# A change to a kernel

A Trainium2 kernel in raw Bass. Each change is traced through the code before it is run; then its result is given, and at the end why.

## The inputs

From the reference program:

~~~python
D_MODEL = 1024
BATCH = 1
SEQ = 256
DEPTH = 1
CHUNK = 64
MIX_WIDTH = D_MODEL
ATT_WIDTH = D_MODEL // 2
HD = 64
N_Q = ATT_WIDTH // HD
N_KV = 2
GROUP = N_Q // N_KV
ML_WIDTH = MIX_WIDTH - ATT_WIDTH
ML_H = 4
ML_D = ML_WIDTH // ML_H
CONV_W = 4
ROPE_THETA = 10000.0
ATT_Q_W = N_Q * HD
ATT_KV_W = N_KV * HD
IN_SIZES = (ATT_Q_W, ATT_KV_W, ATT_KV_W, ML_WIDTH, ML_WIDTH, ML_WIDTH, ML_WIDTH, ML_H, ML_H)
IN_WIDTH = ATT_Q_W + 2 * ATT_KV_W + 4 * ML_WIDTH + 2 * ML_H
N_MEM = 256
MEM_HEADS = 4
MEM_HD = D_MODEL // MEM_HEADS
N_EXPERTS = 32
TOP_K = 4
D_FF = D_MODEL
SWIGLU_LIMIT = 7.0
SWIGLU_ALPHA = 1.702
MOE_BLOCK = 256
DEEPNORM_ALPHA = (2.0 * DEPTH) ** 0.25
DEEPNORM_BETA = (8.0 * DEPTH) ** -0.25
LN_EPS = 1e-5
kernel_name = 'hybrid_swa_mlstm_moe_encoder_layer'
_drawn_inputs = setup_inputs
def setup_inputs(seed: int = 0) -> dict:
    key = jax.random.key(seed)
    ks = iter(jax.random.split(key, 32))
    nrm = lambda shape: jax.random.normal(next(ks), shape, jnp.float32)
    L = DEPTH
    beta = DEEPNORM_BETA
    col_scale = np.concatenate([
        np.ones(ATT_Q_W + ATT_KV_W), np.full(ATT_KV_W, beta),
        np.ones(2 * ML_WIDTH), np.full(ML_WIDTH, beta), np.ones(ML_WIDTH + 2 * ML_H)]).astype(np.float32)
    return {
        'x': nrm((BATCH, SEQ, D_MODEL)),
        'mem': nrm((BATCH, N_MEM, D_MODEL)),
        'w_in': nrm((L, D_MODEL, IN_WIDTH)) * (D_MODEL ** -0.5) * jnp.asarray(col_scale),
        'conv_w': nrm((L, CONV_W, 2 * ML_WIDTH)) * (CONV_W ** -0.5),
        'conv_b': 0.02 * nrm((L, 2 * ML_WIDTH)),
        'attn_sinks': 0.5 * nrm((L, N_Q)),
        'b_igate': 0.1 * nrm((L, ML_H)),
        'b_fgate': jnp.linspace(3.0, 6.0, ML_H)[None, :] + 0.1 * nrm((L, ML_H)),
        'mlstm_norm_w': 1.0 + 0.02 * nrm((L, ML_WIDTH)),
        'w_out': nrm((L, MIX_WIDTH, D_MODEL)) * (MIX_WIDTH ** -0.5) * beta,
        'ln1_g': 1.0 + 0.02 * nrm((L, D_MODEL)),
        'ln1_b': 0.02 * nrm((L, D_MODEL)),
        'w_cq': nrm((L, D_MODEL, D_MODEL)) * (D_MODEL ** -0.5),
        'w_ck': nrm((L, D_MODEL, D_MODEL)) * (D_MODEL ** -0.5),
        'w_cv': nrm((L, D_MODEL, D_MODEL)) * (D_MODEL ** -0.5) * beta,
        'w_co': nrm((L, D_MODEL, D_MODEL)) * (D_MODEL ** -0.5) * beta,
        'ln2_g': 1.0 + 0.02 * nrm((L, D_MODEL)),
        'ln2_b': 0.02 * nrm((L, D_MODEL)),
        'w_router': nrm((L, D_MODEL, N_EXPERTS)) * (D_MODEL ** -0.5),
        'b_router': 0.01 * nrm((L, N_EXPERTS)),
        'w_gu': nrm((L, N_EXPERTS, D_MODEL, 2 * D_FF)) * (D_MODEL ** -0.5) * beta,
        'b_gu': 0.02 * nrm((L, N_EXPERTS, 2 * D_FF)),
        'w_down': nrm((L, N_EXPERTS, D_FF, D_MODEL)) * (D_FF ** -0.5) * beta,
        'b_down': 0.02 * nrm((L, N_EXPERTS, D_MODEL)),
        'ln3_g': 1.0 + 0.02 * nrm((L, D_MODEL)),
        'ln3_b': 0.02 * nrm((L, D_MODEL)),
    }
def setup_inputs(seed=0):
    import zlib
    import numpy as np
    out = dict(_drawn_inputs(seed))
    spreads = {}
    factors = {'conv_b': 8.0,
     'attn_sinks': 56.068,
     'b_igate': 64.0,
     'mlstm_norm_w': 23.522,
     'b_router': 7.414,
     'b_gu': 8.0,
     'b_down': 6.277,
     'ln3_g': 8.03,
     'ln3_b': 7.986}
    for name, (base, spread) in spreads.items():
        noise = np.random.default_rng([zlib.crc32(name.encode()), seed]).standard_normal(out[name].shape)
        drawn = base * np.exp(spread * noise) if base else spread * noise
        out[name] = __import__('jax').numpy.asarray(drawn.astype(out[name].dtype))
    for name, factor in factors.items():
        out[name] = (out[name] * factor).astype(out[name].dtype)
    return out
~~~

## The kernel

This version passes the check below. Parts that the changes do not touch are left out, as marked.

~~~python
from contextlib import ExitStack
import concourse.bass as bass
from concourse import mybir
F32 = mybir.dt.float32
BF16 = mybir.dt.bfloat16
I32 = mybir.dt.int32
U32 = mybir.dt.uint32
ALU = mybir.AluOpType
ACT = mybir.ActivationFunctionType
AX_X = mybir.AxisListType.X
P = 128
D = 1024
SEQ = 256
TT = SEQ // P
# ... lines 15 to 27 left out
N_EXP = 32
TOP_K = 4
# ... lines 30 to 41 left out
SLOTS = 32
GROUPS = P // SLOTS
Q = D // GROUPS
MAX_PASSES = N_EXP + (SEQ * TOP_K) // (SLOTS + 1) + 2
EXP_CHUNKS = 6
UNROLL = 2
LOOPS = N_EXP // UNROLL
# ... lines 49 to 55 left out
HEAVY_AT = RANK_AT.index(UNROLL)
# ... lines 57 to 61 left out
L_ID, L_IOTA, L_KEYROW, L_RANK, L_THR, L_KEY, L_E, L_SEL, L_AID, L_W = 0, 128, 192, 224, 256, 264, 265, 266, 268, 396
L_STRICT = L_W
ROWS = 3 * 8
L_EVEN = L_STRICT + P
def front_slot(piece):
    n = PIECES.index(piece)
    return n % FRONT_SLOTS, n // FRONT_SLOTS + (n % FRONT_SLOTS > 0)
def layer_program(nc, x, memT, x_kv, w_mq, w_in, conv_p, early, early_par, late, w_out, ln_p, ln2_cols, w_cq, w_ck, w_cv, w_co,
                  w_router, b_router, w_gu, b_gu, w_down, b_down, out):
    with ExitStack() as ctx:
        def sb(name, shape, dt=F32):
            return ctx.enter_context(nc.sbuf_tensor(name, shape, dt))
        def sem(name):
            return ctx.enter_context(nc.semaphore(name))
        ring = sb("ring", [P, RING * SLOT])
        res = sb("res", [P, TT, D])
        late_c = sb("late_c", [P, L_W])
        route_c = sb("route_c", [P, 4 * P])
        brow = sb("brow", [P, N_EXP])
        convp = sb("convp", [P, 8, CONV_W + 1])
        bgu3 = sb("bgu3", [P, 2 * D_FF], BF16)
        sm = sb("sm", [P, 400])
        wk = sb("wk", [P, 3424])
        psum = [ctx.enter_context(nc.psum_tensor(f"bank{i}", [P, 512], F32)) for i in range(8)]
        def slot_words(i):
            return ring[:, i * SLOT:(i + 1) * SLOT]
        half = SLOT // 2
        S6, S7, S8, S9, S10, S11 = (slot_words(i) for i in range(6, 12))
        memV = S8[:, 0:half].rearrange("p (t n) -> p t n", t=2)
        ebuf = S8[:, half:SLOT]
        memK = S9[:, 0:half].rearrange("p (k t) -> p k t", k=KT)
        memT_sb = S9[:, half:SLOT].rearrange("p (k t) -> p k t", k=KT)
        qbuf = S10[:, 0:half]
        early_c = S10[:, half:half + E_W]
        head = ring[:, RING * SLOT - KT * HEAD_W:].rearrange("p (k n) -> p k n", k=KT)
        xk, kv_w = head[:, :, 0:SEQ], head[:, :, SEQ:HEAD_W]
        tT = S11[:, 0:half].rearrange("p (k t) -> p k t", k=KT)
        lnp = S11[:, half:SLOT]
# ... lines 100 to 105 stand in the diff
        cqT = qbuf.rearrange("p (m t) -> p m t", m=8)
        decay = ebuf[:, 0:1536].rearrange("p (b h t) -> p b h t", b=3, h=ML_H)
        av = ebuf[:, 1536:2048].rearrange("p (c d) -> p c d", c=4)
        cPT = ebuf.rearrange("p (m h t) -> p m h t", m=2, h=MEM_H)
        cP = S10[:, half:SLOT].rearrange("p (h t m) -> p h t m", h=MEM_H, t=TT)
        sigq = S6[:, 0:2048].rearrange("p (m t) -> p m t", m=8)
        prob = S6[:, 0:2048].rearrange("p (t h k) -> p t h k", t=TT, h=N_Q)
        probT = S6[:, 2048:4096].rearrange("p (t h q) -> p t h q", t=TT, h=N_Q)
        row_parts = S6[0:ROWS, 2048:2560].bitcast(BF16).rearrange("p (t h s) -> p t h s", t=TT, h=ML_H)
        value_parts = S6[:, 2560:2572].bitcast(BF16)
        rest = S6[:, 2576:2592].rearrange("p (i c) -> p i c", i=2)
        ident_b, ones_b = S6[:, 2592:2656].bitcast(BF16), S6[:, 2656:2720].bitcast(BF16)
        row_mask = S6[0:ROWS, 2720:2728]
        qrot = S6[:, 3072:4096].rearrange("p (m t) -> p m t", m=4)
        masked = S6[:, 3072:4096].rearrange("p (t h s) -> p t h s", t=TT, h=ML_H)
        mkT = S7[:, 0:1024].rearrange("p (m t) -> p m t", m=4)
        mv1 = S7[:, 1024:2056].rearrange("p (t h d) -> p t h d", t=TT, h=ML_H)
        sigo = S7[:, 2056:3080].rearrange("p (t n) -> p t n", t=TT)
        akT = S7[:, 3080:3080 + CHUNK + SEQ]
        akrot = S7[:, 3400:3400 + SEQ]
        tri = early_c[:, E_TRI:E_TRI + P]
        cosT, sinT = early_c[:, E_COS:E_COS + SEQ], early_c[:, E_SIN:E_SIN + SEQ]
        negm, posm = early_c[:, E_NEG:E_NEG + P], early_c[:, E_POS:E_POS + P]
        sinks, bgate, normw = (early_c[:, E_PAR:E_PAR + 8], early_c[:, E_PAR + 8:E_PAR + 16],
                               early_c[:, E_PAR + 16:E_PAR + 16 + ML_W])
        ident = late_c[:, L_ID:L_ID + P]
        scaled_ident = late_c[:, L_AID:L_AID + P]
        first_sel = late_c[:, L_SEL:L_SEL + 1]
        ones, strict = route_c[:, 0:P], route_c[:, P:2 * P]
        router_w = route_c[:, 2 * P:4 * P].rearrange("p (k e) -> p k e", k=KT)
        bdown3 = route_c[:, 0:4 * P].bitcast(BF16)
        iota = late_c[:, L_IOTA:L_IOTA + SLOTS]
        key_row = late_c[:, L_KEYROW:L_KEYROW + N_EXP]
        rank_at = late_c[:, L_RANK:L_RANK + N_EXP]
        thresholds = late_c[:, L_THR:L_THR + SEQ // SLOTS]
        key_col = late_c[:, L_KEY:L_KEY + 1]
        e_col = late_c[:, L_E:L_E + 1]
        cv_t1, cv_t2, cv_t4 = (s.rearrange("p (k n) -> p k n", k=KT // 2) for s in (S6[:, 0:half], S6[:, half:SLOT], S7[:, 0:half]))
        cv_s1, cv_s2, cv_s3, cv_s4 = (S7[:, half + 512 * i:half + 512 * i + 512].rearrange("p (k t) -> p k t", k=KT // 2) for i in range(4))
        stage5, stage6, stage7, stage3 = (S7[:, half + 512 * i:half + 512 * i + 512] for i in range(4))
        stage4 = S7[:, 0:512]
# ... lines 147 to 199 left out
        ysb = wk[:, 2176:2688]
# ... lines 201 to 204 left out
        own_count, keys, beaten, placed, pos_row, earlier, npass_row, npass_own = (wk[:, 512 + 32 * i:544 + 32 * i] for i in range(8))
# ... lines 206 to 214 left out
        first, last = wk[:, 2960:2961], wk[:, 2961:2962]
# ... lines 216 to 257 left out
        unit_landed = [sem(f"unit_landed{i}") for i in range(UNROLL * UNITS_PER_EXPERT)]
# ... lines 259 to 297 left out
        hot_ready, hotg_ready, gath_done, xg_ready = sem("hot_ready"), sem("hotg_ready"), sem("gath_done"), sem("xg_ready")
        gcl_ready, sgm_ready, act_ready = sem("gcl_ready"), sem("sgm_ready"), sem("act_ready")
        scT_done, scT_ready, aT_done, aT_ready = sem("scT_done"), sem("scT_ready"), sem("aT_done"), sem("aT_ready")
        y_ready, scattered = sem("y_ready"), sem("scattered")
# ... lines 302 to 306 left out
        y_low = sem("y_low")
# ... lines 308 to 351 left out
        def _(sp):
# ... lines 353 to 379 left out
            for n in range(UNROLL * EXP_CHUNKS):
# ... lines 381 to 415 left out
            def load_later(e0, ending=False):
                passes_till = [sp.value_load(cum_i[0:1, bass.ds(e0 + (u - UNROLL), 1)], min_val=1, max_val=MAX_PASSES) for u in range(UNROLL)]
                experts = [sp.value_load(eid_i[0:1, bass.ds(e0 + u, 1)], min_val=0, max_val=N_EXP - 1) for u in range(UNROLL)]
                for u in range(UNROLL):
                    for i in range(UNITS_PER_EXPERT):
                        if ending and u == UNROLL - 1 and i > 0:
# ... lines 422 to 436 left out
            used_by_first = sp.value_load(npass_i[0:1, 0:1], min_val=1, max_val=SEQ // SLOTS)
            sp.wait_ge(order_ready, 2)
            third = sp.value_load(eid_i[0:1, UNROLL:UNROLL + 1], min_val=0, max_val=N_EXP - 1)
# ... lines 440 to 442 left out
            used_by_second = sp.value_load(cum_i[0:1, 1:2], min_val=1, max_val=MAX_PASSES)
            fourth = sp.value_load(eid_i[0:1, UNROLL + 1:UNROLL + 2], min_val=0, max_val=N_EXP - 1)
            for i in range(UNITS_PER_EXPERT):
                load_in_pieces(fourth, 1, i, used_by_second)
            with sp.Fori(2, LOOPS - 1) as it:
                load_later(it * UNROLL)
            load_later((LOOPS - 1) * UNROLL, ending=True)
            sp.wait_ge(chunk_used[0], sp.value_load(cum_i[0:1, N_EXP - UNROLL:N_EXP - UNROLL + 1], min_val=1, max_val=MAX_PASSES))
# ... lines 451 to 461 left out
        def _(pool):
# ... lines 463 to 492 left out
            nc.gpsimd.memset(scatT, 0.0).then_inc(scT_ready, 1)
# ... lines 494 to 527 left out
        def _(pe):
# ... lines 529 to 789 left out
            def add_rows(t, d):
                mm(psum[2 * t + d][:], scaled_ident, res[:, t, d * 512:(d + 1) * 512], start=False, stop=False, skip_group_check=True)
# ... lines 792 to 816 left out
            pe.wait_ge(co_added, 8)
            close_unit("x2T1", transpose_half(1, 1, b[1]))
            pe.wait_ge(low_taken, 1)
            router(1, 0, lg)
            wait_taken(pe, "x2T1")
            close_unit("logit", router(1, 1, lg))
            mm(psum[5][:], ident, lnp[:, D + 512:2 * D], start=True, stop=False)
            pe.wait_ge(spread_ready, 1)
            pe.wait_ge(centred, 2)
            mm(psum[5][:], rstd_diag, res[:, 1, 512:D], start=False, stop=True).then_inc(high_ready, 1)
            pe.wait_ge(normed, TT + 1)
            pe.wait_ge(sel_ready, 1)
            mm(psum[4][:, 0:32], strict, selm[:, 0, :], start=True, stop=True)
            mm(psum[4][:, 32:64], ones, selm[:, 0, :], start=True, stop=False)
            mm(psum[4][:, 32:64], strict, selm[:, 1, :], start=False, stop=True).then_inc(rank_ready, 1)
            for t in range(TT):
                ins = mm(psum[7][:, 32:64], ones, selm[:, t, :], start=t == 0, stop=t == 1)
            ins.then_inc(rank_ready, 1)
            pe.wait_ge(scT_ready, 1)
            open_sum(0, 0)
            def strip(bank, g):
                return psum[bank][SLOTS * g:SLOTS * g + SLOTS, :]
            def gather(first=False):
                for t in range(TT):
                    if first and t == 1:
                        pe.wait_ge(x2_ready, 1)
                        pe.wait_ge(high_taken, 1)
                    for g in range(GROUPS):
                        ins = mm(strip(6, g)[:, 0:Q], hot[:, t, :], res[:, t, Q * g:Q * g + Q],
                                 start=t == 0, stop=t == 1, skip_group_check=True)
                ins.then_inc(gath_done, 1)
            def transpose_gathered():
                for b in range(2):
                    ins = nc.tensor.transpose(psum[5][:, b * P:(b + 1) * P], xrows.rearrange("p (q b) -> p b q", b=2)[:, b, :], ident)
                ins.then_inc(xgT_done, 1)
            def scatter():
                for t in range(TT):
                    for d in range(2):
# ... lines 855 to 861 stand in the diff
            wait_taken(pe, "logit")
            sel = osel.to_broadcast([P, SLOTS])
            def half_columns(cols, g):
                return cols.rearrange("p (h n) -> p h n", h=2)[:, :, Q * g:Q * g + Q]
            def hidden(bank, g):
                return strip(bank, g).rearrange("p (h n) -> p h n", h=2)
            def open_hidden(bank):
                for g in range(GROUPS):
                    mm(hidden(bank, g), sel, half_columns(bgu3[:], g), start=True, stop=False, skip_group_check=True)
            def gate_and_up(bank, rows, words, c):
                w = words.rearrange("p (j n) -> p j n", j=2)
                for kk in range(2):
                    for g in range(GROUPS):
                        ins = mm(hidden(bank, g), rows[:, kk, c, :], half_columns(w[:, kk, :], g), start=False, stop=2 * c + kk == KT - 1,
                                 skip_group_check=True)
                return ins
            def transpose_gates(j):
                pe.wait_ge(hotg_ready, j + 1)
                for t in range(TT):
                    ins = nc.tensor.transpose(psum[7][:, t * P:(t + 1) * P], hotg[:, t].rearrange("p f s -> p (f s)"), ident)
                ins.then_inc(scT_done, 1)
            def transpose_act(j):
                pe.wait_ge(act_ready, j + 1)
                for b in range(2):
                    ins = nc.tensor.transpose(psum[4][:, b * P:(b + 1) * P], act.rearrange("p (q b) -> p b q", b=2)[:, b, :], ident)
                ins.then_inc(aT_done, 1)
            def open_rows():
                for d in range(2):
                    ins = mm(strip(7, 2 * d), sel, bdown3[:, 512 * d:512 * d + 512], start=True, stop=False, skip_group_check=True)
                ins.then_inc(bias_used, 1)
            def down(words, g, d):
                wd = words.rearrange("p (g b n) -> p g b n", g=GROUPS, b=2)
                for b in range(2):
                    ins = mm(strip(7, 2 * d + b), actT[:, b, g, :], wd[:, g, b, :], start=g == 0 and b == 1, stop=g == GROUPS - 1,
                             skip_group_check=True)
                if d == 0 and g == GROUPS - 1:
                    ins.then_inc(chunk_used[4], 1)
                return ins
# ... lines 900 to 913 left out
            passes = pe.alloc_register("passes")
            pe.reg_mov(passes, 0)
            pe.wait_ge(order_ready, 1)
            passes_of_first = pe.value_load(npass_i[0:1, 0:1], min_val=1, max_val=SEQ // SLOTS)
# ... lines 918 to 920 left out
            def expert_pass(it, u, loads):
                j = pe.snap(passes, min_val=0, max_val=MAX_PASSES)
                def chunk(c):
                    s = chunk_slot(u, c)
                    if c % 2 == 0:
                        pe.wait_ge(slot_landed[s], 16 * (front_loads[s] + loads))
                        pe.wait_ge(unit_landed[u * UNITS_PER_EXPERT + c // 2], it * 16 + 16)
# ... lines 928 to 932 left out
                for c in range(4):
                    gate_and_up(4, xg, chunk(c), c).then_inc(chunk_used[c], 1)
                pe.wait_ge(y_ready, j + 1)
                pe.wait_ge(scT_ready, j + 1)
                scatter()
                transpose_gates(j)
                transpose_act(j)
                pe.wait_ge(hot_ready, j + 2)
                gather()
                pe.wait_ge(aT_ready, j + 2)
                pe.wait_ge(scT_ready, j + 2)
                pe.wait_ge(bdown_moved, 1)
                open_rows()
                low, high = chunk(4), chunk(5)
                for g in range(GROUPS):
                    if g == 2:
                        pe.wait_ge(xrows_ready, j + 2)
                        transpose_gathered()
                    ins = down_both(low, high, g)
                ins.then_inc(chunk_used[5], 1)
                pe.reg_add(passes, passes, 1)
            def last_expert_pass(it, u):
                j = pe.snap(passes, min_val=0, max_val=MAX_PASSES)
                e = pe.snap(ended, min_val=0, max_val=SEQ // SLOTS - 1)
                def chunk(c):
                    s = chunk_slot(u, c)
                    if c < 2:
                        if c == 0:
                            pe.wait_ge(slot_landed[s], 16 * (front_loads[s] + 2))
                            pe.wait_ge(unit_landed[u * UNITS_PER_EXPERT], it * 16 + 16)
                    elif c % 2 == 0:
                        pe.wait_ge(slot_landed[s], 16 * (front_loads[s] + 3))
                    elif c == 3:
                        pe.wait_ge(unit_landed[u * UNITS_PER_EXPERT + 1], it * 16 + 16)
                    return slot_words(s)
                pe.wait_ge(aT_ready, j + 1)
                pe.wait_ge(osel_ready, j + 1)
                pe.wait_ge(y_ready, j + 1)
# ... lines 971 to 982 stand in the diff
                pe.wait_ge(bdown_moved, 1)
                open_half(7, 0)
                open_half(4, 1).then_inc(bias_used, 1)
                low, high = chunk(4), chunk(5)
                for g in range(GROUPS):
                    ins = down_half(7, low, g)
                ins.then_inc(chunk_used[4], 1)
                pe.wait_ge(xrows_ready, j + 2)
                transpose_gathered()
                pe.wait_ge(half_landed, 16)
                down_half(4, high, 0)
                down_half(4, high, 1)
                pe.wait_ge(y_low, e + 1)
                scatter_half(0, 0)
                pe.wait_ge(quarter_landed, 16)
                down_half(4, high, 2)
                pe.wait_ge(unit_landed[u * UNITS_PER_EXPERT + 2], it * 16 + 16)
                down_half(4, high, 3).then_inc(chunk_used[5], 1)
                scatter_half(1, 0)
                pe.wait_ge(y_ready, j + 2)
                scatter_half(0, 1)
                scatter_half(1, 1)
                pe.reg_add(passes, passes, 1)
                pe.reg_add(ended, ended, 1)
            def two_passes(it, u, loads):
                j = pe.snap(passes, min_val=0, max_val=MAX_PASSES)
                def chunk(c):
                    s = chunk_slot(u, c)
                    if c % 2 == 0:
                        pe.wait_ge(slot_landed[s], 16 * (front_loads[s] + loads))
                        pe.wait_ge(unit_landed[u * UNITS_PER_EXPERT + c // 2], it * 16 + 16)
                    return slot_words(s)
                pe.wait_ge(aT_ready, j + 1)
                pe.wait_ge(osel_ready, j + 1)
                pe.wait_ge(xg_ready, j + 1)
                open_hidden(4)
                pe.wait_ge(hot_ready, j + 2)
# ... lines 1020 to 1027 left out
                pe.wait_ge(y_ready, j + 1)
                pe.wait_ge(scT_ready, j + 1)
                scatter()
# ... lines 1031 to 1037 left out
                pe.wait_ge(scT_ready, j + 2)
# ... lines 1039 to 1042 left out
                ins.then_inc(chunk_used[5], 1)
                pe.wait_ge(y_ready, j + 2)
                scatter()
                transpose_gates(j + 1)
                transpose_act(j + 1)
                pe.wait_ge(hot_ready, j + 3)
                gather()
                pe.wait_ge(aT_ready, j + 3)
                pe.wait_ge(osel_ready, j + 2)
                pe.wait_ge(scT_ready, j + 3)
                open_rows()
                for g in range(GROUPS):
                    if g == 2:
                        pe.wait_ge(xrows_ready, j + 3)
                        transpose_gathered()
                    ins = down_both(low, high, g)
                ins.then_inc(chunk_used[5], 1)
                pe.reg_add(passes, passes, 2)
            def keep_warm(n):
                for _ in range(n):
                    mm(psum[5][:, Q:2 * Q], ident, late_c[:, 0:Q], start=True, stop=True)
            def passes_at(place, least=1):
                return pe.value_load(npass_i[0:1, place], min_val=least, max_val=SEQ // SLOTS)
            def all_passes(it, u):
                with pe.Fori(0, passes_at(bass.ds(it * UNROLL + u, 1))):
                    expert_pass(it, u, 2)
            with pe.Fori(0, passes_of_first):
                expert_pass(0, 0, 1)
            pe.wait_ge(tables_ready, 1)
            with pe.Fori(0, passes_at(slice(1, 2), 2), 2):
                two_passes(0, 1, 1)
            heavy_turn = HEAVY_AT // UNROLL
            with pe.Fori(1, heavy_turn) as it:
                for u in range(UNROLL):
                    all_passes(it, u)
            for u in range(UNROLL):
                if u == HEAVY_AT % UNROLL:
                    with pe.Fori(0, passes_at(slice(HEAVY_AT, HEAVY_AT + 1), 2), 2):
# ... lines 1081 to 1098 stand in the diff
                last_expert_pass(LOOPS - 1, UNROLL - 1)
            shifts = ln3p[:, D:2 * D]
            pe.wait_ge(ln_landed[2], 16)
            for i in range(2):
                mm(psum[6 + i][:], ident, shifts[:, 512 * i:512 * i + 512], start=True, stop=False)
            keep_warm(5)
            pe.wait_ge(spread_ready, 2)
            for i in range(2):
                pe.wait_ge(weighted, i + 1)
                mm(psum[6 + i][:], rstd_last, res[:, 0, 512 * i:512 * i + 512], start=False, stop=True).then_inc(shifted, 1)
        @block.scalar
        def _(act_e):
            steps_done = [0]
            af = nc.scalar.activation
            def link(ins):
                steps_done[0] += 1
                ins.then_inc(act_step, 1)
                act_e.wait_ge(act_step, steps_done[0])
            act_e.dma_start(convp[:], conv_p).then_inc(conv_landed, 16)
            act_e.wait_ge(head_landed[HEAD - 1], 16)
            act_e.dma_start(early_c[:, E_PAR:E_W], early_par.rearrange("(o n) -> o n", o=1).to_broadcast([P, E_W - E_PAR])).then_inc(par_landed, 16)
            act_e.wait_ge(zero_done, 2)
            EXP_LN = "natural_log_exp_and_others"
            nc.scalar.preload_act_table_set(EXP_LN)
            act_e.wait_ge(exp1, 1)
            link(af(gneg, gneg, ACT.Exp))
            af(gln, gneg, ACT.Ln, bias=1.0).then_inc(ln1s, 1)
            vals = unit_banks("akav")[1][:, 0:TT * VG].rearrange("p (t d) -> p t d", t=TT)[:, :, 0:P]
            af(av[:, 1, :], vals[:, 0, :], ACT.Copy)
            af(av[:, 3, :], vals[:, 1, :], ACT.Copy)
            af(av[CHUNK:P, 0, :], vals[0:CHUNK, 0, :], ACT.Copy)
            af(av[0:CHUNK, 2, :], vals[CHUNK:P, 0, :], ACT.Copy)
            af(av[CHUNK:P, 2, :], vals[0:CHUNK, 1, :], ACT.Copy).then_inc(taken["akav"], 1)
            wait_taken(act_e, "akav")
            SWAP = [(32 * i, 32 * (i ^ 1)) for i in range(4)]
            for d, o in SWAP:
                af(akrot[d:d + 32, :], akT[o:o + 32, CHUNK:], ACT.Copy).then_inc(krot_ready, 1)
            act_e.wait_ge(slot_landed[front_slot("mq")[0]], 16)
# ... lines 1137 to 1148 left out
            def take_T(u, dst, which=(0, 1)):
                wait_unit(act_e, u)
                for i in which:
                    af(dst[:, 2 * i:2 * i + 2, :], unit_banks(u)[i][:].rearrange("p (m t) -> p m t", m=2), ACT.Copy).then_inc(taken[u], 1)
# ... lines 1153 to 1162 left out
            for d, o in SWAP:
                af(qrot[d:d + 32], aqT[o:o + 32], ACT.Copy).then_inc(qrot_ready, 1)
# ... lines 1165 to 1168 left out
            def copy_values(t, bank):
                af(mv1[:, t, :, 0:P], bank[:].rearrange("p (h d) -> p h d", h=ML_H), ACT.Copy).then_inc(mo_copied, 1)
            act_e.wait_ge(mo_product, 1)
            af(sigo[:, 0, :], psum[2][:], ACT.Copy).then_inc(mo_copied, 1)
            for t in range(TT):
                act_e.wait_ge(sco_ready, t + 1)
                for i in range(2):
                    af(prob[:, t, 4 * i:4 * i + 4, :], psum[4 + 2 * t + i][:].rearrange("p (h k) -> p h k", h=4), ACT.Copy,
# ... lines 1177 to 1197 left out
            def take_products(u, stages):
                wait_unit(act_e, u)
                for stage, bank in zip(stages, unit_banks(u)):
                    af(stage, bank[:], ACT.Copy).then_inc(taken[u], 1)
            take_products("cvA", [values[0][0]])
            for t in range(TT):
                act_e.wait_ge(pT_ready, t + 1)
                for i in range(2):
                    af(probT[:, t, 4 * i:4 * i + 4, :], psum[4 + 2 * t + i][:].rearrange("p (h q) -> p h q", h=4), ACT.Copy).then_inc(pT_read, 1)
# ... lines 1207 to 1211 left out
            def take_transposed(u, t, halves):
                wait_unit(act_e, u)
                for i in halves:
                    af(tT[:, 4 * i:4 * i + 4, t * P:(t + 1) * P], unit_banks(u)[i][:].rearrange("p (k t) -> p k t", k=4), ACT.Copy).then_inc(taken[u], 1)
# ... lines 1216 to 1225 left out
            def copy_query(t, i, bank):
                af(queries[t][i], bank[:].rearrange("p (m t) -> p m t", m=4), ACT.Copy).then_inc(cq_copied, 1)
# ... lines 1228 to 1242 left out
            for h in range(MEM_H):
                act_e.wait_ge(cpT_ready, h + 1)
                af(cPT[:, :, h, :], psum[4 + h][:].rearrange("p (m t) -> p m t", m=2), ACT.Copy).then_inc(cpT_read, 1)
# ... lines 1246 to 1252 left out
            af(tT[:, 0:4, P:2 * P], unit_banks("x2T1")[0][:].rearrange("p (k t) -> p k t", k=4), ACT.Copy).then_inc(low_taken, 1)
            rstd(TT, 1)
            wait_unit(act_e, "x2T1")
            af(tT[:, 4:8, P:2 * P], unit_banks("x2T1")[1][:].rearrange("p (k t) -> p k t", k=4), ACT.Copy).then_inc(taken["x2T1"], 1)
            act_e.wait_ge(centred, 1)
            act_e.wait_ge(rstd_ready, 2)
            af(res[:, 1, 0:512], res[:, 1, 0:512], ACT.Copy, scale=lrs[:, 1:2]).then_inc(scaled_rows, 1)
            af(rstd_diag, ident, ACT.Copy, scale=lrs[:, 1:2]).then_inc(spread_ready, 1)
            act_e.wait_ge(high_ready, 1)
            af(res[:, 1, 512:D], psum[5][:], ACT.Copy).then_inc(high_taken, 1)
            act_e.wait_ge(gath_done, 1)
            af(xrows, psum[6][:, 0:Q], ACT.Copy).then_inc(xrows_ready, 1)
            act_e.wait_ge(xgT_done, 1)
            af(wk[:, 0:2 * P], psum[5][:, 0:2 * P], ACT.Copy).then_inc(xg_ready, 1)
# ... lines 1267 to 1271 left out
            def passes_till(place, least):
                return act_e.value_load(cum_i[0:1, place:place + 1], min_val=least, max_val=MAX_PASSES - N_EXP + least)
# ... lines 1274 to 1276 left out
            def gates(j):
                act_e.wait_ge(scT_done, j + 1)
                af(scatT, psum[7][:, 0:SEQ], ACT.Copy).then_inc(scT_ready, 1)
            def gathered(j, columns):
                act_e.wait_ge(gath_done, j + 1)
                af(xrows, psum[6][:, 0:Q], ACT.Copy).then_inc(xrows_ready, 1)
                act_e.wait_ge(xgT_done, j + 1)
                af(columns, psum[5][:, 0:2 * P], ACT.Copy).then_inc(xg_ready, 1)
            def rows_out(j):
                act_e.wait_ge(chunk_used[5], j + 1)
                af(ysb, psum[7][:], ACT.Copy).then_inc(y_ready, 1)
            def one_pass(j):
                sigmoid(j)
                gates(j)
                gathered(j + 1, wk[:, 0:2 * P])
                rows_out(j)
            def two_passes(j):
                gathered(j + 1, sm[:, 0:2 * P])
                gates(j)
                sigmoid(j)
                sigmoid(j + 1)
                rows_out(j)
                gates(j + 1)
                gathered(j + 2, wk[:, 0:2 * P])
                rows_out(j + 1)
            till_first = passes_till(0, 1)
            with act_e.Fori(0, till_first) as j:
                one_pass(j)
            till_second = passes_till(1, 3)
            with act_e.Fori(till_first, till_second, 2) as j:
                two_passes(j)
            till_heavy = passes_till(HEAVY_AT - 1, HEAVY_AT + 1)
            with act_e.Fori(till_second, till_heavy) as j:
                one_pass(j)
            past_heavy = passes_till(HEAVY_AT, HEAVY_AT + 3)
            with act_e.Fori(till_heavy, past_heavy, 2) as j:
                two_passes(j)
            till_last = passes_till(N_EXP - 2, N_EXP + 1)
            with act_e.Fori(past_heavy, till_last) as j:
                one_pass(j)
            with act_e.Fori(till_last, passes_till(N_EXP - 1, N_EXP + 2)) as j:
                sigmoid(j)
                gates(j)
# ... lines 1320 to 1326 stand in the diff
                af(ysb_high, psum[4][:], ACT.Copy).then_inc(y_ready, 1)
            nc.scalar.preload_act_table_set(EXP_LN)
            rstd(2 * TT, 0)
            rstd(2 * TT, 1)
            act_e.wait_ge(scale_ready, 1)
            af(rstd_last, ident, ACT.Copy, scale=lrs[:, 0:1]).then_inc(spread_ready, 1)
            for i in range(2):
                act_e.wait_ge(shifted, i + 1)
                af(normal_rows[:, 512 * i:512 * i + 512], psum[6 + i][:], ACT.Copy).then_inc(final_ready, 1)
        @block.vector
        def _(dve):
            steps_done = [0]
            v = nc.vector
            def link(ins):
                steps_done[0] += 1
                ins.then_inc(dve_step, 1)
                dve.wait_ge(dve_step, steps_done[0])
            def bc(ap, shape):
                return ap.to_broadcast(shape)
            for i in range(HEAD):
                dve.wait_ge(head_landed[i], 16)
            link(v.tensor_tensor(mo_s1, x_quarter[1][0], x_quarter[1][1], ALU.add))
            v.tensor_tensor(mo_s2, mo_s1, x_quarter[0][0], ALU.subtract).then_inc(mo_rows, 1)
            wait_unit(dve, "akav")
            v.tensor_tensor(mo_s3, x_quarter[0][0], x_quarter[1][0], ALU.subtract)
            dve.wait_ge(mo_rows, 1)
            v.tensor_tensor(mo_s4, x_quarter[0][1], mo_s2, ALU.subtract).then_inc(mo_rows, 1)
            dve.wait_ge(par_landed, 16)
            link(v.tensor_tensor(gi, unit_banks("akav")[1][:, 0:TT * VG].rearrange("p (t g) -> p t g", t=TT)[:, :, P:VG],
                                 bc(bgate.rearrange("p (o g) -> p o g", o=1), [P, TT, 8]), ALU.add))
            link(v.tensor_scalar(gneg, gi[:, :, 4:8], -1.0, None, ALU.mult))
            v.tensor_tensor(gneg, gneg, gi[:, :, 4:8], ALU.min).then_inc(exp1, 1)
            dve.wait_ge(zero_done, 2)
            v.tensor_copy(akT[:, CHUNK:], unit_banks("akav")[0][:, 0:SEQ]).then_inc(taken["akav"], 1)
            dve.wait_ge(ln1s, 1)
            v.scalar_tensor_tensor(out=logf, in0=gi[:, :, 4:8], scalar=0.0, in1=gln, op0=ALU.min, op1=ALU.subtract).then_inc(logf_ready, 1)
            def conv(u, dst, m0):
                dve.wait_ge(conv_landed, 16)
# ... lines 1365 to 1729 left out
            v.tensor_tensor(hot, hot, bc(selm[:, :, 0:1], [P, TT, SLOTS]), ALU.mult).then_inc(hot_ready, 1)
# ... lines 1731 to 1770 left out
            link(v.scalar_tensor_tensor(out=last, in0=first, scalar=-1.0, in1=npass_own[:, 0:1], op0=ALU.add, op1=ALU.add))
            v.tensor_copy(tables_i[0:1, 1:2 * N_EXP], placed_rows[0:1, 1:2 * N_EXP]).then_inc(tables_ready, 1)
            link(v.tensor_scalar(first, first, -1.0, None, ALU.add))
            link(v.scalar_tensor_tensor(out=dest, in0=bc(cumrow.rearrange("p (o e) -> p o e", o=1), [P, TT, N_EXP]), scalar=float(SLOTS),
                                        in1=dest, op0=ALU.mult, op1=ALU.add))
            for t in range(TT):
                ins = v.tensor_tensor(tmp8[:, 4 * t:4 * t + 4], onehot[:, 4 * t:4 * t + 4], bc(dest[:, t:t + 1, :], [P, TOP_K, N_EXP]), ALU.mult)
            link(ins)
            ins = v.reduce_sum(rel, tmp8, AX_X)
            link(ins)
            v.tensor_scalar(nwt[:, 12:13], rel[:, 0:1], 0.0, None, ALU.mult).then_inc(y_ready, 1)
            eqf = eq.rearrange("p t k s -> p (t k) s")
            def mark_tokens(chain):
                chain(v.tensor_tensor(eqf, bc(iota.rearrange("p (o s) -> p o s", o=1), [P, 8, SLOTS]), bc(rel.rearrange("p (j o) -> p j o", o=1), [P, 8, SLOTS]),
                                      ALU.is_equal))
                return v.tensor_scalar(rel, rel, -float(SLOTS), None, ALU.add)
            def sum_tokens():
                for t in range(TT):
                    ins = v.reduce_sum(hot[:, t, :], eq[:, t].rearrange("p k s -> p s k"), AX_X)
                ins.then_inc(hot_ready, 1)
            def mark_gates(chain):
                chain(v.tensor_tensor(eqf, eqf, bc(gate.rearrange("p (j o) -> p j o", o=1), [P, 8, SLOTS]), ALU.mult))
                for t in range(TT):
                    ins = v.reduce_sum(hotg1[:, t, :], eq[:, t].rearrange("p k s -> p s k"), AX_X)
                chain(ins)
                for t in range(TT):
                    ins = v.tensor_copy(hotg[:, t], bc(hotg1[:, t:t + 1, :], [P, GROUPS, SLOTS]))
                ins.then_inc(hotg_ready, 1)
            def mark_expert(chain):
                chain(v.tensor_scalar(began, first, 0.0, None, ALU.is_le))
                v.scalar_tensor_tensor(out=osel, in0=last, scalar=0.0, in1=began, op0=ALU.is_gt, op1=ALU.mult).then_inc(osel_ready, 1)
                v.tensor_scalar(first, first, -1.0, None, ALU.add)
                chain(v.tensor_scalar(last, last, -1.0, None, ALU.add))
            link(mark_tokens(link))
            dve.wait_ge(rexp_ready, 2)
            link(v.reciprocal(rsum, rsum))
            link(v.tensor_tensor(gate.rearrange("p (t k) -> p t k", t=TT), eg, bc(rsum.rearrange("p (t o) -> p t o", o=1), [P, TT, TOP_K]), ALU.mult))
            mark_gates(link)
            dve.wait_ge(bdown_moved, 1)
            dve.wait_ge(tables_ready, 1)
            def passes_till(place, least):
# ... lines 1812 to 1818 stand in the diff
                    ins.then_inc(dve_step, 1)
                    dve.wait_ge(dve_step, j * STEPS + (loop_base + count[0]))
                dve.wait_ge(gath_done, j + 1)
                mark_tokens(chain)
                sum_tokens()
                dve.wait_ge(chunk_used[3], j + 1)
                v.tensor_scalar(gcl, psum[bank][:, 0:Q], LIMIT, None, ALU.min).then_inc(gcl_ready, 1)
                chain(v.tensor_scalar(ucl, psum[bank][:, Q:2 * Q], LIMIT, -LIMIT, ALU.min, ALU.max))
                dve.wait_ge(sgm_ready, j + 1)
                chain(v.tensor_tensor(sgm, sgm, gcl, ALU.mult))
# ... lines 1829 to 1834 stand in the diff
                dve.wait_ge(bias_used, j + 1)
                mark_expert(chain)
                assert count[0] == STEPS
            till_first = passes_till(0, 1)
            with dve.Fori(0, till_first) as j:
                one_pass(j)
            till_second = passes_till(1, 3)
            with dve.Fori(till_first, till_second, 2) as j:
                one_pass(j)
                one_pass(j + 1, bank=6)
            till_heavy = passes_till(HEAVY_AT - 1, HEAVY_AT + 1)
            with dve.Fori(till_second, till_heavy) as j:
                one_pass(j)
            past_heavy = passes_till(HEAVY_AT, HEAVY_AT + 3)
            with dve.Fori(till_heavy, past_heavy, 2) as j:
                one_pass(j)
                one_pass(j + 1, bank=6)
            till_last = passes_till(N_EXP - 2, N_EXP + 1)
            with dve.Fori(past_heavy, till_last) as j:
                one_pass(j)
            spread, spread_low = dve.alloc_register("spread"), dve.alloc_register("spread_low")
# ... lines 1856 to 1862 stand in the diff
                    v.bn_stats(lst[:, t, 0, :], psum[2 * t][:])
                dve.reg_add(spread_low, spread, 2)
                dve.reg_add(spread, spread, 4)
            low_halves = dve.snap(spread_low, min_val=2, max_val=4 * SEQ // SLOTS)
            tail = [0]
            def link(ins):
                tail[0] += 1
                ins.then_inc(tail_step, 1)
                dve.wait_ge(tail_step, tail[0])
            for t in range(TT):
                dve.wait_ge(scattered, low_halves + (t + 1))
                link(v.bn_stats(lst[:, t, 1, :], psum[2 * t + 1][:]))
                v.bn_aggr(lag[:, t, :], lst[:, t].rearrange("p c s -> p (c s)")).then_inc(var_ready, 1)
            dve.wait_ge(ln_landed[2], 16)
            def centre(t, i):
                c = slice(512 * i, 512 * i + 512)
                return v.scalar_tensor_tensor(out=res[:, t, c], in0=psum[2 * t + i][:], scalar=lag[:, t, 0:1], in1=ln3p[:, c], op0=ALU.subtract, op1=ALU.mult)
            dve.wait_ge(var_ready, 2 * TT + TT)
            centre(0, 0).then_inc(weighted, 1)
            dve.wait_ge(lnlog_ready, 2 * TT + TT)
            newton(lrs, lag[:, :, 1], 2, nwt[:, 8:10]).then_inc(scale_ready, 1)
            centre(0, 1).then_inc(weighted, 1)
            for i in range(2):
                ins = centre(1, i)
            link(ins)
            dve.wait_ge(scale_ready, 1)
            for i in range(2):
                c = slice(512 * i, 512 * i + 512)
                v.scalar_tensor_tensor(out=res[:, 1, c], in0=res[:, 1, c], scalar=lrs[:, 1:2], in1=ln3p[:, D + 512 * i:D + 512 * i + 512], op0=ALU.mult,
                                       op1=ALU.add).then_inc(last_ready, 1)
def tables():
    import numpy as np
    f = np.float32
    inv = (f(1.0) / (f(10000.0) ** (np.arange(0, HD, 2, dtype=f) / f(HD)))).astype(f)
    ang = np.arange(SEQ, dtype=f)[:, None] * inv[None, :]
    ang = np.concatenate([ang, ang], axis=-1).T
    i = np.arange(P)
    early = np.zeros((P, E_PAR), f)
# ... lines 1901 to 1955 left out
~~~

## The check

Each version is built for the chip and then run in the instruction-level simulator with its race detector on. The run must end, and the outputs must be finite and agree with the reference within bounds. A version can fail by a data race, a semaphore race, a deadlock, NaN or inf, wrong values, a read of memory that it has not written, or a refusal by the build. The simulator fills memory that was never written with NaN and refuses most reads of bytes that still belong to an earlier tile. The race detector takes semaphore waits and drains, with what follows from them, as order. Queue order serves between TensorE's matmuls and transposes, except in the row-tile case below; on another engine it does not order a compute instruction's write after an earlier compute instruction's read, whatever the distance. It also counts as data races, when nothing orders them, two engines on one PSUM bank and 32-partition quadrant, reads included; two matmuls from different row tiles of one tiling mode into one bank and quadrant; and two Pool instructions in which different Q7 cores both read or both write the same 16 partitions, the cores being counted from each operand's start partition. A wait on an engine's compute instruction covers its earlier compute instructions. Most reads of SBUF or PSUM bytes last written under another tensor's name are refused, padding included.

## Change 1, to the kernel above

~~~diff
--- before.py
+++ after.py
@@ -100,6 +100,7 @@
         ln3p = S6[:, 0:2 * D]
         normal_rows, rstd_last = S6[:, 2 * D:3 * D], S6[:, 3 * D:3 * D + P]
         ysb_high = S6[:, 3 * D + P:3 * D + P + 512]
+        ysb_low = S7[:, 0:512]
         aqT = qbuf[:, 0:1024].rearrange("p (m t) -> p m t", m=4)
         mqT = qbuf[:, 1024:2048].rearrange("p (m t) -> p m t", m=4)
         hm = qbuf[:, 1024:2048].rearrange("p (t h d) -> p t h d", t=TT, h=ML_H)
@@ -855,7 +856,7 @@
                         r = slice(64 * d, 64 * d + 64)
                         mm(psum[2 * t + d][:], scatT[r, t * P:(t + 1) * P], ysb[r, :], start=False, stop=False, skip_group_check=True)
             def scatter_half(t, d):
-                y = (ysb, ysb_high)[d]
+                y = (ysb_low, ysb_high)[d]
                 mm(psum[2 * t + d][:], scatT[:, t * P:(t + 1) * P], y, start=False, stop=True, skip_group_check=True).then_inc(scattered, 1)
             pe.wait_ge(hot_ready, 1)
             gather(first=True)
@@ -971,12 +972,14 @@
                 open_hidden(4)
                 pe.wait_ge(xg_ready, j + 1)
                 for c in range(4):
-                    if c == 3:
+                    if c > 1:
                         keep_warm(4)
                     gate_and_up(4, xg, chunk(c), c).then_inc(chunk_used[c], 1)
+                pe.wait_ge(scT_ready, j + 1)
+                pe.wait_ge(hot_ready, j + 2)
+                scatter()
                 transpose_gates(j)
                 transpose_act(j)
-                pe.wait_ge(hot_ready, j + 2)
                 gather()
                 pe.wait_ge(aT_ready, j + 2)
                 pe.wait_ge(scT_ready, j + 2)
@@ -1081,18 +1084,16 @@
                         two_passes(heavy_turn, u, 2)
                 else:
                     all_passes(heavy_turn, u)
-            with pe.Fori(heavy_turn + 1, LOOPS - 1) as it:
+            with pe.Fori(heavy_turn + 1, LOOPS - 2) as it:
                 for u in range(UNROLL):
                     all_passes(it, u)
+            for t in range(TT):
+                for d in range(2):
+                    add_rows(t, d)
+            for u in range(UNROLL):
+                all_passes(LOOPS - 2, u)
             for u in range(UNROLL - 1):
                 all_passes(LOOPS - 1, u)
-            for t in range(TT):
-                for d in range(2):
-                    add_rows(t, d)
-            before_last = pe.snap(passes, min_val=1, max_val=MAX_PASSES)
-            pe.wait_ge(y_ready, before_last + 1)
-            pe.wait_ge(scT_ready, before_last + 1)
-            scatter()
             ended = pe.alloc_register("ended")
             pe.reg_mov(ended, 0)
             with pe.Fori(0, passes_at(slice(N_EXP - 1, N_EXP))):
@@ -1320,7 +1321,7 @@
                 act_e.wait_ge(gath_done, j + 2)
                 af(xrows, psum[6][:, 0:Q], ACT.Copy).then_inc(xrows_ready, 1)
                 act_e.wait_ge(chunk_used[4], j + 1)
-                af(ysb, psum[7][:], ACT.Copy).then_inc(y_low, 1)
+                af(ysb_low, psum[7][:], ACT.Copy).then_inc(y_low, 1)
                 act_e.wait_ge(xgT_done, j + 2)
                 af(wk[:, 0:2 * P], psum[5][:, 0:2 * P], ACT.Copy).then_inc(xg_ready, 1)
                 act_e.wait_ge(chunk_used[5], j + 1)
@@ -1812,7 +1813,7 @@
                 return dve.value_load(cum_i[0:1, place:place + 1], min_val=least, max_val=MAX_PASSES - N_EXP + least)
             STEPS = 7
             loop_base = steps_done[0]
-            def one_pass(j, bank=4):
+            def one_pass(j, bank=4, last=False):
                 count = [0]
                 def chain(ins):
                     count[0] += 1
@@ -1829,6 +1830,8 @@
                 v.scalar_tensor_tensor(out=act, in0=ucl, scalar=1.0, in1=sgm, op0=ALU.add, op1=ALU.mult).then_inc(act_ready, 1)
                 dve.wait_ge(aT_done, j + 1)
                 v.tensor_copy(actT, psum[4][:, 0:2 * P].rearrange("p (b g s) -> p b g s", b=2, g=GROUPS)).then_inc(aT_ready, 1)
+                if last:
+                    v.memset(ysb, 0.0)
                 dve.wait_ge(scT_done, j + 1)
                 dve.wait_ge(hot_ready, j + 2)
                 mark_gates(chain)
@@ -1856,7 +1859,7 @@
             dve.reg_mov(spread, 0)
             dve.reg_mov(spread_low, 0)
             with dve.Fori(till_last, passes_till(N_EXP - 1, N_EXP + 2)) as j:
-                one_pass(j)
+                one_pass(j, last=True)
                 before = dve.snap(spread, min_val=0, max_val=4 * SEQ // SLOTS)
                 for t in range(TT):
                     dve.wait_ge(scattered, before + (t + 1))
~~~

### Trace

**Step 1. The hunks.**
- H1: new name `ysb_low = S7[:, 0:512]` (ring slot 7, fp32).
- H2: `scatter_half` takes `(ysb_low, ysb_high)[d]` instead of `(ysb, ysb_high)`; banks 0–3, semaphore `scattered`.
- H3: in `last_expert_pass`, `keep_warm(4)` runs at c = 2 and 3 (bank 5, columns 256–511). `scT_ready >= j+1`, `hot_ready >= j+2` and `scatter()` come before `transpose_gates(j)`.
- - H4: the PE loop that starts at `heavy_turn + 1` ends at `LOOPS - 2`; `add_rows` (banks 0–3) comes before turn 14, which is traced statically. The `before_last` snap, its waits on `y_ready` and `scT_ready`, and the `scatter()` before the last loop are removed.
- H5: ACT copies bank 7 to `ysb_low`, with `y_low`.
- H6–H8: `one_pass` gets `last=False`. If true, `v.memset(ysb, 0.0)` runs after the `actT` copy. The final DVE loop passes `last=True`.

**Step 2. Is S7 free in the last expert?** `chunk_slot` is left out. `ysb_high` and `ln3p` lie in S6 and stay live during every pass of expert 31, so S6 cannot be a slot of expert 31. SP first waits `chunk_used[0]` for the total through expert 30, which matches S6 being that expert's chunk 0. Chunks load in pairs: `if c % 2 == 0` waits `unit_landed[... c // 2]`. That fits S6 and S7 being one unit of u = 0. The mapping and SP's lines 451–461 are not printed, so this remains a residual risk. No printed line puts expert 31's weights or a late load into S7.

**Step 3. Writes and reads of `ysb_low`.** ACT writes after `chunk_used[4] >= j+1`, which expert 31's `down_half(7, low, ...)` raises. PE's reads of expert 30's weights are earlier in its queue, and PE waited for their landing, so both the WAR and the WAW with the DMA are ordered. PE reads after `y_low >= e+1`: e = 0 needs 1, e = 1 needs 2. On trip 2 ACT rewrites after the next `chunk_used[4]`, and trip 1's `scatter_half(0,0)` and `(1,0)` precede that increment on PE. The slice is 512 fp32 words, like a bank. The tensor name is `ring` for both writer and reader.

**Step 4. Does the moved scatter see expert 30's last rows?** Let the first trip have j = n. `rows_out(n-1)` raises `y_ready` to n+1, since DVE raised it once at start. `last_expert_pass` waits `y_ready >= j+1` at entry, which replaces the removed wait. `gates(n-1)` gives `scT_ready` n+1, and it is waited on. `ysb` and `scatT` are thus the pair of pass n-1. The next overwrite of `scatT` is ACT's `gates(n)`, behind `scT_done >= n+1`, raised by `transpose_gates(n)` after the scatter. Expert 30's contribution is added once.

**Step 5. Do later trips add it again?** On trip n, DVE waits `aT_done >= n+1`, raised by `transpose_act(n)` after `scatter()`. Then it copies `actT` and memsets `ysb`. The PE read is finished, and ACT's earlier write to `ysb` is ordered through `y_ready` and PE. On trip n+1, PE waits `hot_ready >= n+3`. That comes from `sum_tokens()` in DVE's `one_pass(n+1)`, later in the queue than the memset, and a wait on a compute instruction covers earlier compute instructions. The scatter then reads zeros times a finite `scatT`, so it adds zero. Two memsets on successive trips are separated by DVE's own `dve_step` waits in `mark_gates(chain)`. With one trip, the memset result is never read.

**Step 6. Bank conflict with `bn_stats`?** DVE reads banks 0 and 2 at the end of trip n, after `scattered >= before+1` and `before+2`. The scatter of trip n+1 writes those banks. `hot_ready >= n+3` is raised after both `bn_stats` in DVE's queue, so the new wait orders them. Banks 1 and 3 are read only in the tail: after k trips `spread_low` is 4(k-1)+2, and the waits reach 4k-1 and 4k, the two `scatter_half(·,1)`. The ordinary `scatter` does not raise `scattered`, so the counts keep their meaning. It precedes the halves of its own trip, so the final statistics see complete sums.

**Step 7. Can the earlier `hot_ready` wait deadlock?** `one_pass(j)` on DVE needs `gath_done >= j+1`, from the previous gather, to raise `hot_ready` to j+2. Ahead of it stand only the previous trip's waits: `scattered`, raised on PE before this trip, and `bias_used`, likewise. ACT need not move first. There is no cycle.

**Step 8. `keep_warm` at c = 2.** It writes bank 5 with `start=True`. The Trainium skill's PSUM page says two engines in one bank × quadrant collide whichever columns they touch. ACT's reader is the copy `psum[5][:, 0:2*P]`, which raises `xg_ready`. PE waits `xg_ready >= j+1` before the chunk loop, and the next transpose into bank 5 comes later in PE's queue. DVE does not touch bank 5 here. Clearing the bits harms nothing, since bank 5 holds no open sum. Bank 4's open accumulation is another bank.

**Step 9. `add_rows` before turn 14.** It uses `start=False` into banks 0–3, already opened by `open_sum` and earlier scatters. `res` stays unchanged until DVE's `centre` in the tail. Addition commutes apart from rounding. It uses all 128 rows, while `scatter` uses 64-row tiles: d = 0 in banks 0 and 2, d = 1 in 1 and 3. Different row tiles of the 64-row mode never meet in a bank.

**Step 10. Loop bounds.** Turns heavy_turn+1 to 13 run in the loop, then 14 for both u, then 15 for u = 0, then expert 31. Every expert is covered if heavy_turn is below 13; `RANK_AT` is left out. The static `unit_landed` wait at turn 14 is 14·16+16 = 240, the same as the formula in the loop. `all_passes` was already called with Python integers.

**Step 11. The name `last`.** The parameter shadows the AP `last` only inside `one_pass`. `mark_expert` is defined outside and closes over the AP. The memset is not chained, so `count[0] == STEPS` still holds at 7. Its operand is fp32 SBUF, legal on VectorE.

**Step 12. Forecast.** No fault follows from the printed lines. The riskiest new access on printed lines is trip two's scatter, which reads zeroed `ysb` and writes banks 0 and 2 after `bn_stats`. `pe.wait_ge(hot_ready, j + 2)` closes both. The residual doubt is S7's owner in the omitted `chunk_slot` and SP lines. The forecast is a pass.

Verdict before the run: it passes the check (chance of passing: 84 in 100).

### Result

The version passed the check.

## Why change 1 passed

A near version failed with a data race:

~~~text
PsumBankConflict: PSUM bank conflict (core 0): PE WRITE(bank0) and the earlier DVE READ(bank0) both use PSUM bank 0, partitions 0-31, and nothing orders them: the earlier instruction is DVE instruction #1212 and engine PE is only synchronized with DVE instructions through #1209.
Prior Instruction I-4480 : DVE BNStats wait:S[scattered]>=R[DVE_tmp_4477] out=[dt.float32@sm_set+220:[[400, 128], [1, 6]]] in=[dt.float32@bank0_set:[[512, 128], [1, 512]]] 
[cut]
~~~

From that version to this one:

~~~diff
--- before.py
+++ after.py
@@ -977,8 +977,8 @@
                     gate_and_up(4, xg, chunk(c), c).then_inc(chunk_used[c], 1)
                 pe.wait_ge(scT_ready, j + 1)
+                pe.wait_ge(hot_ready, j + 2)
                 scatter()
                 transpose_gates(j)
                 transpose_act(j)
-                pe.wait_ge(hot_ready, j + 2)
                 gather()
                 pe.wait_ge(aT_ready, j + 2)
~~~

The easiest place to break is trip two of expert 31. The moved `scatter()` now writes banks 0 to 3 in every trip of `last_expert_pass`, right after the four `gate_and_up` chunks, while DVE's previous trip may still be in `v.bn_stats(lst[:, t, 0, :], psum[2 * t][:])`. The waits left before it on DVE's semaphores, such as `pe.wait_ge(osel_ready, j + 1)`, are met by DVE instructions issued before those statistics.

`pe.wait_ge(hot_ready, j + 2)` closes this. With j = n+1 it needs n+3, which `sum_tokens()` of `one_pass(n+1)` raises, behind both `bn_stats` in DVE's queue. By the check's rule, a wait on an engine's compute instruction covers its earlier compute instructions.

The near version has that wait after `scatter()`. Its message names a PE write and a DVE BNStats read on bank0, partitions 0-31, with PE synchronized only through #1209 while the read is #1212. Likely #1209 is the `osel_ready` increment: two `tensor_scalar` instructions on `first` and `last` stand between it and the statistics. The deciding rule is the check's: two engines on one bank and quadrant must be ordered. The Trainium skill's PSUM page calls the same overlap a hardware error.

For expert 31 the old kernel called `scatter()` once, before the last loop. Its `scatter_half` calls stood after the same `hot_ready` wait.

The trace in hindsight. The forecast was right, and step 6 decided it: it names the pair of the near version's message and the wait that orders it.

One false detail, in step 7: "Ahead of it stand only the previous trip's waits: `scattered`, raised on PE before this trip, and `bias_used`, likewise." The previous `one_pass` also waits on `gath_done`, `chunk_used[3]`, `sgm_ready`, `aT_done`, `scT_done` and DVE's own `hot_ready` and `dve_step`. All of those waits but the last `dve_step` one stand before the `osel_ready` increment that PE waits for at entry, so they are already met; that last one needs only DVE itself, and there is still no cycle.

Step 2 rested on the left-out `chunk_slot` and SP lines, and step 10 partly on the left-out `RANK_AT`. The pass settles both doubts for the simulator: neither a conflict on S7 nor a missed expert showed. The chip was not run.

To carry over. When a PSUM write moves into a loop whose earlier trip ends with another engine's read of that bank, find a wait before the write whose increment is on that read or on a later compute instruction of that reader. Count it for trip two.
